# A change to a kernel

A Trainium2 kernel in Tile. Each change is traced through the code before it is run; then its result is given, and at the end why.

## The inputs

From the reference program:

~~~python
D_MODEL = 1024
BATCH = 1
SEQ = 256
DEPTH = 2
PLE_DIM = 256
N_EVEN = (DEPTH + 1) // 2
N_ODD = DEPTH // 2
DA_HEADS = 4
DA_HEAD_DIM = 64
DA_V_DIM = 2 * DA_HEAD_DIM
DA_QK_WIDTH = DA_HEADS * 2 * DA_HEAD_DIM
DA_WIDTH = DA_HEADS * DA_V_DIM
ROPE_THETA = 500000.0
ROT_DIM = DA_HEAD_DIM // 4
Q_BLOCK = 128
SC_WIDTH = 512
SC_WIDTH_CONV = 3
EVEN_IN_WIDTH = 3 * DA_QK_WIDTH // 2 * 2 // 2 * 0 + DA_QK_WIDTH * 2 + DA_WIDTH + 3 * SC_WIDTH
GM_WIDTH = D_MODEL
GM_GROUPS = 8
GM_GROUP_CH = GM_WIDTH // GM_GROUPS
GM_CHUNK = 128
D_FF = 2816
N_EXPERTS = 8
TOP_K = 2
MOE_BLOCK = 256
RMS_EPS = 1e-6
LN_EPS = 1e-5
HEAD_DIM = 64
D_MIX = D_MODEL
N_MIXERS = 4
N_GROUP_HEADS = D_MIX // (N_MIXERS * HEAD_DIM)
QB = 128
NEG = -1e30
TINY = 1e-30
BIG = 1e9
SWA_HEADS = N_GROUP_HEADS
SWA_KV_HEADS = 2
SWA_WINDOW = 128
MLA_HEADS = N_GROUP_HEADS
MLA_Q_RANK = 3 * D_MODEL // 16
MLA_KV_RANK = D_MODEL // 8
MLA_NOPE = 64
MLA_ROPE = 32
MLA_V = 64
ROPE_THETA_2 = 10000.0
NSA_CMP_LEN = 32
def setup_inputs(seed=0):
    out = dict(first_inputs(seed))
    for name, value in second_inputs(seed + 1).items():
        if name != "x":
            out[name + "_2"] = value
    return out
def setup_inputs(seed=0):
    import zlib
    import numpy as np
    out = dict(_drawn_inputs(seed))
    spreads = {}
    factors = {'ln_ple': 3.44,
     'c_ln_b': 4.944,
     'norm_mix_g_2': 8.0,
     'norm_mlp_g_2': 4.542,
     'b_ada_2': 2.674,
     'swa_sinks_2': 28.112,
     'mla_q_norm_g_2': 8.0,
     'mla_kv_norm_g_2': 8.0,
     'nsa_cmp_pos_k_2': 8.0,
     'nsa_cmp_pos_v_2': 31.15,
     'nsa_cmp_k_w1_2': 4.334,
     'nsa_cmp_k_w2_2': 4.198,
     'final_norm_g_2': 8.293}
    for name, (base, spread) in spreads.items():
        noise = np.random.default_rng([zlib.crc32(name.encode()), seed]).standard_normal(out[name].shape)
        drawn = base * np.exp(spread * noise) if base else spread * noise
        out[name] = jnp.asarray(drawn.astype(out[name].dtype))
    for name, factor in factors.items():
        out[name] = (out[name] * factor).astype(out[name].dtype)
    return out
~~~

## The kernel

This version passes the check below. Parts that the changes do not touch are left out, as marked.

~~~python
import contextlib
import math
import concourse.bass as bass
import concourse.tile as tile
from concourse import mybir
F32 = mybir.dt.float32
F32R = mybir.dt.float32r
BF = mybir.dt.bfloat16
I32 = mybir.dt.int32
U32 = mybir.dt.uint32
AF = mybir.ActivationFunctionType
OP = mybir.AluOpType
AX = mybir.AxisListType
PSUM = bass.MemoryType.PSUM
T = 256
# ... lines 16 to 139 left out
class Prog:
# ... lines 141 to 147 left out
    def pool(self, name, bufs=1, **k):
# ... lines 149 to 151 left out
    def psum(self, tag, name, shape=(128, 512), dt=F32):
        if tag not in self.banks:
            tag = "ac"
# ... lines 155 to 158 left out
    def ac(self, name, shape=(128, 512), dt=F32):
        return self.psum("ac", name, shape, dt)
# ... lines 161 to 164 left out
    def after(self, *ins):
        with contextlib.ExitStack() as st:
            for i in ins:
                st.enter_context(self.tc.issue_after(i.ins))
            yield
    def add(self, gen, follows=False):
# ... lines 171 to 200 left out
        self.at = []
# ... lines 202 to 251 left out
    def half(self, raw):
# ... lines 253 to 255 left out
        with self.after(*self.hold):
            self.halved = (nc.scalar.activation(hi, raw, AF.Copy),
# ... lines 258 to 296 left out
    def hilo(self, hi, lo, src):
        self.nc.scalar.activation(hi, src, AF.Copy)
# ... lines 299 to 313 left out
    def mmT(self, ps, w, x, j, nk=KD, start=True, m=128):
# ... lines 315 to 318 left out
        for k in range(nk):
            for p, q in ((whi, xhi), (whi, xlo), (wlo, xhi)):
                nc.tensor.matmul(ps, p[:, k, j:j + m], q[:, k, :], start=start and n == 0, stop=n == 3 * nk - 1,
                                 skip_group_check=True)
                n += 1
    def mmX(self, ps, x, w, tb, c0=0, nc_=256):
# ... lines 325 to 328 left out
        t = slice(128 * tb, 128 * tb + 128)
        for k in range(KD):
            for p, q in ((xhi, whi), (xhi, wlo), (xlo, whi)):
                nc.tensor.matmul(ps, p[:, k, t], q[:, k, c0:c0 + nc_], start=n == 0, stop=n == 3 * KD - 1,
                                 skip_group_check=True)
                n += 1
    def mmT2(self, pss, w, x, cs, shared=True, m=(128, 128)):
# ... lines 336 to 338 left out
        for k in range(KD):
            for n, (ps, c) in enumerate(zip(pss, cs)):
                for i, (p, q) in enumerate(((whi, xhi), (wlo, xhi), (whi, xlo))):
                    nc.tensor.matmul(ps, p[:, k, c:c + m[n]], q[:, k, :], start=k == i == 0 and not (n and shared),
                                     stop=k == KD - 1 and i == 2, skip_group_check=True)
    def mmX2(self, ps, x, w):
# ... lines 345 to 347 left out
        for k in range(KD):
            for b in range(2):
                t = slice(128 * b, 128 * b + 128)
                for i, (p, q) in enumerate(((xhi, whi), (xhi, wlo), (xlo, whi))):
                    nc.tensor.matmul(ps[:, b], p[:, k, t], q[:, k], start=k == i == 0 and not b,
                                     stop=k == KD - 1 and i == 2, skip_group_check=True)
    def xt(self, name, n=T):
        return self.p_x.tile([128, KD, n], F32R, tag="X", name=name)
    def out_pair(self, i, h):
# ... lines 357 to 359 left out
        ps = self.ac("oTp", (128, 2, 2, 128))
        for j in range(2):
            nc.vector.tensor_scalar(hg[:, j], h[:, j], g[:, 2 * i + j:2 * i + j + 1], None, op0=OP.mult)
            for b in range(2):
                nc.tensor.transpose(ps[:, b, j], hg[:, j, 128 * b:128 * b + 128], self.ident)
# ... lines 365 to 464 left out
    def spread(self, rc):
        nc = self.nc
        dg = self.p_s.tile([128, 2, 128], F32, tag="diag", name="diag")
        ps = self.psum("st", "rsp", (128, T))
        for b in range(2):
            d = nc.vector.tensor_scalar(dg[:, b], self.ident, rc[:, b:b + 1], None, op0=OP.mult)
            nc.tensor.matmul(ps[:, 128 * b:128 * b + 128], self.ones, dg[:, b], start=True, stop=True)
        r = self.p_s.tile([128, T], F32, tag="nr", name="nr", bufs=2)
        a = nc.scalar.activation(r, ps, AF.Copy)
# ... lines 474 to 478 left out
    def finish(self, i, ps, gate=None):
# ... lines 480 to 503 left out
    def ffn(self, nf, up, dkey, nxt, gate=None):
        acc = [self.ac(f"y{i}", (128, 2, T)) for i in range(4)]
        G = {}
        def down(f):
# ... lines 508 to 513 left out
            for dt in range(KD):
                ps = acc[dt // 2][:, dt % 2]
                n = 0
                for k in range(2):
                    for p, q in ((whi, ghi), (whi, glo), (wlo, ghi)):
                        self.nc.tensor.matmul(ps, p[:, k, 128 * dt:128 * dt + 128], q[:, k, :],
                                              start=f == 0 and n == 0 and dt % 2 == 0, stop=last and n == 5,
                                              skip_group_check=True)
# ... lines 522 to 533 left out
        ghi = self.p_ph.tile([128, 2, T], F32R, tag="ghi", name="ghi", bufs=2)
        glo = self.p_ph.tile([128, 2, T], F32R, tag="glo", name="glo", bufs=2)
        return ghi, glo
    def setup(self):
        nc, a = self.nc, self.a
        self.p_c = self.pool("const")
        self.home(self.pool("raw", 2 * self.nraw), self.nraw)
        self.p_hi = self.pool("hi", 2 * self.look + 2)
        self.p_lo = self.pool("lo", 2 * self.look + 2)
        for pool, tag in ((self.p_hi, "hi"), (self.p_lo, "lo")):
            self.home(pool, self.look + 1, tag, lambda i: self.i_get > self.i_three + 1 and i < self.i_raw2 - 6)
            self.homes[-1]["all"] = self.look + 1
        self.p_s = self.pool("small", 2)
        self.p_x = self.pool("x", 4)
        self.pm = self.pool("pm", 1, space=PSUM)
    def setup2(self):
        nc, a, c = self.nc, self.a, self.p_c
        self.hT = c.tile([128, KD, T], F32, name="hT")
        for i in range(4):
            nc.sync.dma_start(self.hT[:, 2 * i:2 * i + 2], a["xT"][:, 2 * i:2 * i + 2])
        self.sv = c.tile([128, 224], F32, name="sv_sb")
        nc.scalar.dma_start(self.sv, a["vec"])
        self._load(nc.scalar)
        self.svo = dict(VEC)
        self.bada = self.sv[:, 128:224]
        self.fill()
        self.ones = c.tile([128, 128], F32, name="ones")
        nc.vector.memset(self.ones, 1.0)
        self.eps_rms = c.tile([128, 1], F32, name="eps_rms")
        nc.vector.memset(self.eps_rms, RMS_EPS)
        t = self.p_ph.tile([128, 1], F32, name="t0")
        nc.scalar.activation(t, self.eps_rms, AF.Identity)
        self.eps_ln = c.tile([128, 1], F32, name="eps_ln")
        nc.vector.memset(self.eps_ln, LN_EPS)
        jp = self.p_ph.tile([128, 128], F32, name="jp")
        nc.gpsimd.iota(jp, pattern=[[-1, 128]], base=0, channel_multiplier=1, allow_small_or_imprecise_dtypes=True)
        self.ident = c.tile([128, 128], F32, name="ident")
        nc.vector.tensor_scalar(self.ident, jp, 0.0, None, op0=OP.is_equal)
        self.identr = c.tile([128, 128], F32R, name="identr")
        nc.vector.tensor_scalar(self.identr, jp, 0.0, None, op0=OP.is_equal)
        self.begin_x(self.col("ln_mix", 0))
        hl, last = [], ()
        for i in range(4):
            with self.after(*last):
                last = self.prep_x(i, self.hT[:, 2 * i:2 * i + 2])
            if i < 2:
                with self.after(*last):
                    hl.append(self.half(self.raws[0][i]))
                last = self.halved
        with self.after(*last):
            self._split(hl)
            self.pump()
        with self.after(*self.halved):
            for i in range(4):
                last = self.prep_r(i, self.hT[:, 2 * i:2 * i + 2], False)
        self.first = last
    def tables(self):
        nc, c = self.nc, self.p_c
        dn = c.tile([128, 384], F32, name="dn")
        nc.gpsimd.iota(dn[:, :128], pattern=[[-1, 128]], base=0, channel_multiplier=1,
                       allow_small_or_imprecise_dtypes=True)
        nc.gpsimd.iota(dn[:, 128:], pattern=[[-1, 256]], base=128, channel_multiplier=1,
                       allow_small_or_imprecise_dtypes=True)
        self.dn = dn
        self.mb = c.tile([128, 384], F32, name="mb")
        nc.vector.tensor_scalar(self.mb, dn, 0.0, -BIG, op0=OP.is_lt, op1=OP.mult)
        nc.vector.tensor_sub(dn, dn, self.mb)
    def col(self, nm, l=0, n=8):
        o = self.svo[nm] + l * n
        return self.sv[:, o:o + n]
    def late_consts(self):
        nc, c = self.nc, self.p_c
        self.dsw = c.tile([128, 384], F32, name="dsw")
        nc.vector.tensor_scalar(self.dsw, self.dn, 128.0, BIG, op0=OP.is_ge, op1=OP.mult)
        nc.vector.tensor_add(self.dsw, self.dsw, self.dn)
        self.dcm = c.tile([128, 2, 16], F32, name="dcm")
        nc.gpsimd.iota(self.dcm, pattern=[[128, 2], [-16, 16]], base=-31, channel_multiplier=1,
                       allow_small_or_imprecise_dtypes=True)
        t = c.tile([128, 2, 16], F32, name="dcm_t")
        nc.vector.tensor_scalar(t, self.dcm, 0.0, BIG, op0=OP.is_lt, op1=OP.mult)
# ... lines 614 to 619 stand in the diff
        self.qsc = c.tile([128, 6], F32, name="qsc")
        for s0 in range(3):
            for h in range(4):
                nc.gpsimd.memset(self.qsc[64 * (h % 2):64 * (h % 2) + 64, 2 * s0 + h // 2:2 * s0 + h // 2 + 1],
                                 0.125 / SLOPES[3 * h + s0])
        pi = c.tile([128, 2], F32, name="posb")
        nc.gpsimd.iota(pi, pattern=[[128, 2]], base=0, channel_multiplier=1, allow_small_or_imprecise_dtypes=True)
        self.ropeB = self.rope_tables(pi, FREQ_B, "B")
    def rope_tables(self, pos, freqs, nm):
        nc, c = self.nc, self.p_c
        n = len(freqs)
        fr = self.p_s.tile([128, n], F32, tag="rfr", name="rfr", bufs=1)
        for i, f in enumerate(freqs):
            nc.gpsimd.memset(fr[:, i:i + 1], f)
        ang = self.p_s.tile([128, 2, 16], F32, tag="rang", name="rang", bufs=1)[:, :, :n]
        k = self.p_s.tile([128, 2, 16], F32, tag="rk", name="rk", bufs=1)[:, :, :n]
        ki = self.p_s.tile([128, 2, 16], I32, tag="rki", name="rki", bufs=1)[:, :, :n]
        for b in range(2):
            nc.vector.tensor_scalar(ang[:, b], fr, pos[:, b:b + 1], None, op0=OP.mult)
        nc.vector.tensor_scalar(ki, ang, 1.0 / (2 * math.pi), None, op0=OP.mult)
        nc.vector.tensor_copy(k, ki)
        c1 = 6.28125
        c2 = 0.0019350051879882812
        c3 = 2 * math.pi - c1 - c2
        for cc in (c1, c2, c3):
            nc.vector.scalar_tensor_tensor(ang, k, -cc, ang, op0=OP.mult, op1=OP.add)
        nc.vector.tensor_scalar(k, ang, math.pi, -2 * math.pi, op0=OP.is_gt, op1=OP.mult)
        nc.vector.tensor_add(ang, ang, k)
        nc.vector.tensor_scalar(k, ang, -math.pi, 2 * math.pi, op0=OP.is_lt, op1=OP.mult)
        nc.vector.tensor_add(ang, ang, k)
        nc.vector.tensor_scalar(ang, ang, 3.14159, -3.14159, op0=OP.min, op1=OP.max)
        cos = c.tile([128, 2, n], F32, name="cos" + nm)
        sin = c.tile([128, 2, n], F32, name="sin" + nm)
        nc.scalar.activation(sin, ang, AF.Sin)
        nc.scalar.activation(cos, ang, AF.Sin, scale=0.5)
        nc.vector.tensor_mul(cos, cos, cos)
        nc.vector.tensor_scalar(cos, cos, -2.0, 1.0, op0=OP.mult, op1=OP.add)
        return cos, sin
    def rope(self, t1, t2, cos, sin, shape, pool, nm):
        nc = self.nc
        u = [pool.tile(list(shape), F32, tag=f"{nm}{i}", name=f"{nm}{i}") for i in range(4)]
        nc.vector.tensor_mul(u[0], t1, cos)
        nc.vector.tensor_mul(u[1], t2, sin)
        nc.vector.tensor_mul(u[2], t2, cos)
        nc.vector.tensor_mul(u[3], t1, sin)
        nc.vector.tensor_sub(t1, u[0], u[1])
        nc.vector.tensor_add(t2, u[2], u[3])
    def ple_proj(self, l):
        nc, a = self.nc, self.a
        pt, hi, lo = self.pt
        w = self.get(("pple", l))
        self.hilo(hi, lo, pt)
        pp = self.big("pp", [128, KD, T])
        for i in range(4):
            ps = self.ac("pps", (128, 2, T))
            for j in range(2):
                self.mmT(ps[:, j], w, (hi, lo), 128 * (2 * i + j), nk=2)
            self.nc.scalar.activation(pp[:, 2 * i:2 * i + 2], ps, AF.Copy)
        return pp
    def ple(self, l, nxt):
        nc = self.nc
        p = self.p_ph
        pt = p.tile([128, 2, T], F32, name="pt")
        nc.scalar.dma_start(pt, self.a["pT"][l])
        self.pt = (pt, p.tile([128, 2, T], F32R, name="pThi"), p.tile([128, 2, T], F32R, name="pTlo"))
        pp = self.ple_proj(l)
        x = self.nx[0:2]
        for i in range(4):
            w = self.get(("gple", l, i))
            if i == 3:
                self.pump()
            ps = self.mm("pg", (128, 2, T))
            if i:
                for j in range(2):
                    self.mmT(ps[:, j], w, x, 128 * j)
            else:
                self.mmT2([ps[:, 0], ps[:, 1]], w, x, (0, 128))
                self.get_r()
                self.begin_x(*nxt)
            sg = self.p_ph.tile([128, 2, T], F32, tag="sg", name="sg", bufs=2)
# ... lines 700 to 707 left out
    def ada_init(self):
# ... lines 709 to 714 left out
        nc.vector.tensor_reduce(self.csel, self.ident.rearrange("p (g c) -> p c g", c=8), axis=AX.X, op=OP.add)
    def ada(self, pool, l):
# ... lines 717 to 719 left out
        for k0 in range(0, 64, 2):
            if k0:
                yield
# ... lines 723 to 730 left out
        ps = self.psum("st", "adaps", (128, 6, 8))
# ... lines 732 to 738 left out
    def da_mixer(self):
# ... lines 740 to 762 left out
        wait = []
# ... lines 764 to 792 left out
        def trans(h):
            ps = self.ac("qkT", (128, 512))
            for c0 in (0, 512):
                for b in range(2):
                    nc.tensor.transpose(ps[:, c0 // 2 + 128 * b:c0 // 2 + 128 * b + 128],
                                        qk[:, b, c0 + 128 * h:c0 + 128 * h + 128], self.ident)
            nc.scalar.activation(qp[0:64, h, 0], ps[0:64, 0:256], AF.Copy)
            nc.scalar.activation(qp[64:128, h, 1], ps[64:128, 0:256], AF.Copy)
# ... lines 801 to 836 left out
    def da_norm(self, i, oA, xhi, xlo):
        nc, p = self.nc, self.p_ph
        while len([h for h in oA if h // 2 == i]) < 2:
            yield
# ... lines 841 to 848 left out
        yield
        ps = self.ac("onT", (128, 2, T))
        for h in (0, 1):
            o = oA[2 * i + h]
            for b in range(2):
                nc.vector.tensor_scalar(o[:, b], o[:, b], r[:, 2 * h + b:2 * h + b + 1], None, op0=OP.mult)
                nc.tensor.transpose(ps[:, h, 128 * b:128 * b + 128], o[:, b], self.ident)
        sl = slice(2 * i, 2 * i + 2)
# ... lines 857 to 859 left out
    def da_tables(self, posi, posf, lpt, lpp, lsum):
# ... lines 861 to 864 left out
        nc.vector.tensor_reduce(lsum, lpp, axis=AX.X, op=OP.add)
# ... lines 866 to 876 left out
    def softmax(self, s, ps, op, dist, scale, nm, sm, sink=None):
        nc = self.nc
        for b, sl in ((0, slice(0, 128)), (1, slice(128, 384))):
# ... lines 880 to 887 left out
    def ptrans(self, e, nm):
        nc = self.nc
        ps = self.psum("pT", "pTp", (128, 384))
        for i, (c, o) in enumerate(((0, 0), (128, 128), (256, 256))):
            nc.tensor.transpose(ps[:, o:o + 128], e[:, c:c + 128], self.ident)
        return ps
    def da_head(self, h, qp, kT, v, oA):
        nc, p = self.nc, self.p_ph
        S = []
# ... lines 897 to 900 left out
        yield
# ... lines 902 to 908 left out
        yield
        nc.vector.reciprocal(sm, sm)
        nc.vector.tensor_scalar(sm[:, 1], sm[:, 1], self.nlam, None, op0=OP.mult)
        for b, sl in ((0, slice(0, 128)), (1, slice(128, 384))):
# ... lines 913 to 915 left out
        yield
        ps = self.ptrans(E[0], "w")
        pt = p.tile([128, 384], F32, tag="pt", name="pt", bufs=2)
        nc.scalar.activation(pt, ps, AF.Copy)
        yield
        o = self.psum("oT", "oT", (128, 2, 128))
        hs = slice(128 * h, 128 * h + 128)
# ... lines 923 to 926 left out
        nc.scalar.activation(oA[h], o, AF.Copy)
    def gm_consts(self):
# ... lines 929 to 933 left out
        nc.vector.scalar_tensor_tensor(tri, self.dn[:, 0:128], 1e20, self.ident, op0=OP.is_ge, op1=OP.add)
# ... lines 935 to 943 left out
    def gm_mixer(self):
# ... lines 945 to 950 left out
        sums = p.tile([128, 2, 4], F32, name="lns")
# ... lines 952 to 967 left out
        def ln():
            mu = p.tile([128, 2], F32, name="lnmu")
            nc.vector.tensor_reduce(mu, sums, axis=AX.X, op=OP.add)
# ... lines 971 to 977 left out
            yield
            for tb in range(2):
# ... lines 980 to 982 left out
                yield
# ... lines 984 to 994 left out
        for i in range(4):
            ps = self.ac("vs", (128, 2, 2, 128))
# ... lines 997 to 1008 left out
    def moe(self, nxt):
# ... lines 1010 to 1027 left out
        def rows(s, b, q, f):
            ps = self.ac("xtp", (128, 512), F32R)
# ... lines 1030 to 1033 left out
        def act(out, ps):
            return nc.scalar.activation(out, ps, AF.Copy)
# ... lines 1036 to 1048 left out
        for b in range(2):
            nc.tensor.transpose(lp[:, b], lgs[:, 128 * b:128 * b + 128], self.ident[:NE, :NE])
# ... lines 1051 to 1084 left out
        nc.vector.tensor_reduce(place, w8, axis=AX.X, op=OP.add)
# ... lines 1086 to 1088 left out
        def placed(out, x):
            nc.vector.tensor_mul(w8, Pm, x[:, None, :].to_broadcast(sq))
            return nc.vector.tensor_reduce(out, w8, axis=AX.X, op=OP.add)
# ... lines 1092 to 1100 left out
        nc.vector.tensor_reduce(ovm, over, axis=AX.X, op=OP.max)
# ... lines 1102 to 1145 left out
        def slotsT(S, es, ghl, z=""):
# ... lines 1147 to 1154 left out
            nc.vector.tensor_reduce(gs, pg, axis=AX.X, op=OP.add)
            for n0 in range(0, m, 2):
                n1 = min(n0 + 2, m)
                ps = self.ac("STp", (128, 2, T), F32R)
# ... lines 1159 to 1167 left out
        def gather(e):
            S = slots((e,)) if e else first
            last = [None, None]
            g = self.p_x.tile([128, 2, KD, 128], F32R, tag="X", name="xg")
            for i in range(2):
                for s in range(2):
                    ps = self.psum("ac" if s or e else "mm", "xgp", (128, 4, 128))
# ... lines 1175 to 1179 left out
                    if s:
                        last[0] = nc.scalar.activation(o, ps, AF.Copy)
                    else:
                        last[1] = nc.vector.tensor_copy(o, ps)
                    yield
# ... lines 1185 to 1190 left out
        def gather_plain():
            g = self.big("xs", [128, KD, NE - NL, 64])
            for e0 in range(NL, NE, 3):
# ... lines 1194 to 1196 left out
                yield
                for k in range(KD):
                    ps = self.ac("xgp", (128, n, 64))
# ... lines 1200 to 1204 left out
                    if k % 2:
                        nc.scalar.activation(o, ps, AF.Copy)
                        yield
# ... lines 1208 to 1217 left out
        def up(e, f, prev):
            n = 512 if f < 5 else 256
            H = []
            for nm in ("m1", "m3"):
# ... lines 1222 to 1225 left out
                if e < NL:
                    g = xg[e]
                    for key in up_keys(nm, e, f):
                        whi, wlo = self.get(key)
                        for k in range(whi.shape[1]):
                            for s, w in ((0, whi), (0, wlo), (1, whi)):
                                nc.tensor.matmul(ps[:, :n], g[s][:, m // 3], w[:, k], start=m == 0,
                                                 stop=m == 23, skip_group_check=True)
                                m += 1
                        self.tick()
                else:
# ... lines 1237 to 1239 left out
                    for h in range(2):
                        for key in keys[2 * h:2 * h + 2]:
                            w[key[2] % 2, key[3]] = self.get(key)
                        for k in range(4 * h, 4 * h + 4):
                            for q in range(2):
# ... lines 1245 to 1247 left out
                                nc.tensor.matmul(ps[64 * q:64 * q + 64, :c], g[:, k], x[:, kk], start=k == 0,
                                                 stop=k == KD - 1, skip_group_check=True)
# ... lines 1250 to 1255 left out
            for z, c in ((slice(0, 128), n),) if e < NL or f < 2 else ((slice(0, 64), 512), (slice(64, 128), 256)):
# ... lines 1257 to 1260 left out
        def gtrans(e, f):
            t = G.pop((e, f))
            ps = self.psum("gT", "gTp", (128, 4, 128))
            if e < NL:
                nf = 4 if f < 5 else 2
                for j in range(nf):
                    nc.tensor.transpose(ps[:, j], t[:, 128 * j:128 * j + 128], self.ident)
# ... lines 1268 to 1273 left out
            for j in range(4):
                c = 128 if f < 2 or j < 2 else 64
                nc.tensor.transpose(ps[:, j, :c], t[:c, 128 * j:128 * j + 128], self.ident[:c, :c])
# ... lines 1277 to 1282 left out
        def down(e, f):
            if e < NL:
# ... lines 1285 to 1287 left out
                for h, key in enumerate(down_keys(e, f)):
                    whi, wlo = self.get(key)
                    for q in range(2):
                        for k in range(2):
                            kk = 2 * h + k
                            for i, (l, r) in enumerate(((hi, whi), (hi, wlo), (lo, whi))):
                                nc.tensor.matmul(Y[e][q], l[:, kk], r[:, k, 512 * q:512 * q + 512],
                                                 start=f == 0 and h == 0 and k == 0 and i == 0,
                                                 stop=f == 5 and k == 1 and i == 2, skip_group_check=True)
# ... lines 1297 to 1301 left out
            for key in down_keys(e, f):
                w = self.get(key)
                n = key[2] % 2
                for k in range(2):
                    kk = 2 * key[3] + k
                    for q in range(2):
                        nc.tensor.matmul(Y[e][64 * q:64 * q + 64], gt[:, kk, 64 * n:64 * n + 64],
                                         w[:, k, 512 * q:512 * q + 512], start=key[2] == 0 and kk == 0,
                                         stop=key[2] == 5 and k == 1, skip_group_check=True)
                self.done()
                self.tick()
        def combine(e):
# ... lines 1314 to 1317 left out
            for q in range(2):
                sl = slice(512 * q, 512 * q + 512)
# ... lines 1320 to 1322 left out
            yield
            for i in range(4):
                ps = self.ac("sc", (128, 2, T))
# ... lines 1326 to 1331 left out
                yield
        def combine_plain(e):
# ... lines 1334 to 1337 left out
            yield
            for i in range(2):
                P = [self.ac("sc", (128, 2, T)) for _ in range(2)]
                for j in range(2):
                    c = 256 * i + 128 * j
                    for q in range(2):
                        z = slice(64 * q, 64 * q + 64)
# ... lines 1345 to 1353 left out
                yield
# ... lines 1355 to 1377 left out
    def moe_rest(self, xtk, cni, slots, slotsT, ghl):
# ... lines 1379 to 1381 left out
        with tc.If(n > 128):
            xg = [p.tile([128, 4, 128], F32, tag="gtl", name="xg2", bufs=2) for _ in range(2)]
            W = [self.p_x.tile([128, 2048], F32, tag="X", name="w2") for _ in range(2)]
# ... lines 1385 to 1400 left out
            for e, off in [(e, 128) for e in range(NL)] + [(e, o) for e in range(NL, NE) for o in (64, 192)]:
                S = slots((e,), off)
                ST, gs = slotsT(S, (e,), ghl)
                P = [self.ac("P20"), self.ac("P21")]
# ... lines 1405 to 1413 left out
                for f in range(6):
# ... lines 1415 to 1426 left out
                    for j in range(n // 128):
                        nc.tensor.transpose(gT[:, j], t[:, 128 * j:128 * j + 128], self.ident)
                    nc.vector.tensor_copy(tt[:, :n // 128], gT[:, :n // 128])
                    for h in range(n // 256):
                        w = load(("m2", e, f, h))
                        for q in range(2):
                            for k in range(2):
                                nc.tensor.matmul(Y[q], tt[:, 2 * h + k], w[:, k, 512 * q:512 * q + 512],
                                                 start=f == 0 and h == 0 and k == 0, stop=f == 5 and k == 1,
                                                 skip_group_check=True)
# ... lines 1437 to 1463 left out
    def group(self, ps, w, x, c0, m, bias, half=None):
# ... lines 1465 to 1468 left out
        t = self.p_ph.tile([128, T], F32, tag="zt", name="zt", bufs=3)
# ... lines 1470 to 1472 left out
    def mix2(self, l):
# ... lines 1474 to 1501 left out
        def put(out, tb, rows=slice(0, 128), scale=1.0, cols=slice(0, T), b=None):
            t, b0 = tb
            nc.scalar.activation(out, t[rows, cols], AF.Identity, bias=(b0 if b is None else b)[rows], scale=scale)
        def transposed(z, m, out, row0=0):
            ps = self.ac("zT", (128, 2, 128))
            for b in range(2):
                nc.tensor.transpose(ps[:, b, :m], z[row0:row0 + m, 128 * b:128 * b + 128],
                                    self.ident[row0:row0 + m, row0:row0 + m])
            nc.vector.tensor_copy(out, ps[:, :, :m])
        def values(nm, tb, m=128):
# ... lines 1512 to 1514 left out
            yield o
# ... lines 1516 to 1523 left out
        put(m1[:108], z1, slice(0, 108))
        gl = p.tile([128, 2, 12], F32, name="gl")
        kpe = p.tile([128, 2, 32], F32, name="kpe")
        ps = self.ac("z1T", (128, 2, 44))
        for b in range(2):
            nc.tensor.transpose(ps[:, b], m1[64:108, 128 * b:128 * b + 128], self.ident[64:108, 64:108])
# ... lines 1530 to 1545 left out
        def twice(tb, nm):
            t, b = tb
            r = [p.tile([128, T], F32, tag="kd", name=f"{nm}{i}", bufs=4) for i in range(2)]
            for i in range(2):
                d, o = slice(64 * i, 64 * i + 64), slice(64 - 64 * i, 128 - 64 * i)
# ... lines 1551 to 1560 left out
        for i, nm in enumerate("kv"):
            t = p.tile([128, T], F32, name="c" + nm + "2")
            d = slice(64 * i, 64 * i + 64)
# ... lines 1564 to 1607 left out
    def pair(self, po, kt, i, q, k, v, dist, slopes, ahi, alo, sinks=None, gates=None, part=(True, True), scale=None):
        nc, p = self.nc, self.p_ph
        S = [self.psum(t, "S", (128, 384)) for t in ("S", "mm")]
# ... lines 1611 to 1613 left out
        yield
# ... lines 1615 to 1629 left out
        yield
        nc.vector.reciprocal(sm, sm)
        for n in range(2):
            if gates is not None:
                nc.vector.tensor_mul(sm[:, n], sm[:, n], gates[n])
            for b, sl in ((0, slice(0, 128)), (1, slice(128, 384))):
                nc.vector.tensor_scalar(s[n][:, sl], s[n][:, sl], sm[:, n, b:b + 1], None, op0=OP.mult)
        yield
        pt = []
        for n in range(2):
            pp = self.ptrans(s[n], "w")
            pt.append(p.tile([128, 384], F32, tag="pt", name="pt", bufs=4))
            nc.scalar.activation(pt[n], pp, AF.Copy)
        yield
        def pv(o):
            for n in range(2):
                nc.tensor.matmul(o[n], v[n][:, 0], pt[n][:, 0:256], start=part[0], stop=False, skip_group_check=True)
            for n in range(2):
                nc.tensor.matmul(o[n][:, 128:256], v[n][:, 1], pt[n][:, 256:384], start=False, stop=part[1],
                                 skip_group_check=True)
        self.pv_out(po, kt + i, ahi, alo, part, pv)
    def pv_out(self, po, kk, ahi, alo, part, f):
        if part[0]:
            po[kk] = self.psum("oT", "oT", (128, T))
        o = po[kk]
        f((o[0:64], o[64:128]))
        if part[1]:
            self.hilo(ahi[:, kk], alo[:, kk], o)
    def cmp_pair(self, po, i, q, slopes, ahi, alo, gates):
        nc, p = self.nc, self.p_ph
        assert self.compressed
        S = [self.psum(t, "Sc", (128, 2, 16)) for t in ("S", "mm")]
        for b in range(2):
            for n in range(2):
                nc.tensor.matmul(S[n][:, b, :15], q[n][:, 128 * b:128 * b + 128], self.kcmp[64 * n:64 * n + 64, :15],
                                 start=True, stop=True)
        yield
        s = p.tile([128, 2, 2, 16], F32, tag="cs", name="cs", bufs=3)
        sv = s[:, :, :, :15]
        nm = p.tile([128, 2, 2], F32, tag="nm", name="nm", bufs=4)
        sm = p.tile([128, 2, 2], F32, tag="sm", name="sm", bufs=4)
        for n in range(2):
            nc.vector.tensor_sub(sv[:, n], S[n][:, :, :15], self.dcm[:, :, :15])
            nc.vector.tensor_scalar(sv[:, n], sv[:, n], slopes[n], None, op0=OP.mult)
        nc.vector.tensor_reduce(nm, sv, axis=AX.X, op=OP.max, negate=True)
        for n in range(2):
            for b in range(2):
                nc.scalar.activation(sv[:, n, b], sv[:, n, b], AF.Exp, bias=nm[:, n, b:b + 1],
                                     accum_out=sm[:, n, b:b + 1])
        yield
        nc.vector.reciprocal(sm, sm)
        for n in range(2):
            nc.vector.tensor_mul(sm[:, n], sm[:, n], gates[n])
            nc.vector.tensor_mul(sm[:, n], sm[:, n], self.cval)
            for b in range(2):
                nc.vector.tensor_scalar(sv[:, n, b], sv[:, n, b], sm[:, n, b:b + 1], None, op0=OP.mult)
        yield
        pp = self.psum("pT", "cTp", (16, 2, T))
        for n in range(2):
            for b in range(2):
                nc.tensor.transpose(pp[:15, n, 128 * b:128 * b + 128], sv[:, n, b], self.ident)
        pt = p.tile([16, 2, T], F32, tag="cpt", name="cpt", bufs=1)
        nc.scalar.activation(pt[:15], pp[:15], AF.Copy)
        yield
        def pv(o):
            for n in range(2):
                nc.tensor.matmul(o[n], self.vcmp[:15], pt[:15, n], start=False, stop=True, skip_group_check=True)
        self.pv_out(po, 4 + i, ahi, alo, (False, True), pv)
    def compress(self, l, cc, p):
        nc, sw = self.nc, self.sw
        self.kcmp = p.tile([128, 16], F32, name="kcmp")
        self.vcmp = p.tile([16, 64], F32, name="vcmp")
        for x in "kv":
            w1 = self.big("cw1" + x, [128, 16, 128])
            nc.scalar.dma_start(w1, self.a["cw1" + x][l])
            pos = sw["pos" + x]
            blk = p.tile([128, 16, 16], F32, tag="cpt", name="blk", bufs=1)
            c = cc[x]
            for j in range(2):
                src = c[:, 16 * j:16 * j + 240].rearrange("p (n j i) -> p j n i", j=8, i=2)[:, :, :, 0]
# ... lines 1710 to 1718 stand in the diff
            nc.vector.tensor_mul(u[:, :15], hT[:, :15], hT[:, :15])
            nc.vector.tensor_scalar(u[:, :15], u[:, :15], 0.044715, 1.0, op0=OP.mult, op1=OP.add)
            nc.vector.tensor_mul(u[:, :15], u[:, :15], hT[:, :15])
            nc.vector.tensor_scalar(u[:, :15], u[:, :15], -2.0 * math.sqrt(2.0 / math.pi), 80.0, op0=OP.mult,
                                    op1=OP.min)
            nc.scalar.activation(u[:, :15], u[:, :15], AF.Exp)
            nc.vector.tensor_scalar(u[:, :15], u[:, :15], 1.0, None, op0=OP.add)
            nc.vector.reciprocal(u[:, :15], u[:, :15])
            nc.vector.tensor_mul(hT[:, :15], hT[:, :15], u[:, :15])
            yield
            po = self.ac("cmo", (128, 64))
            if x == "k":
                nc.tensor.matmul(po[:, :15], sw["w2k"].rearrange("p a b -> p (a b)"), hT[:, :15], start=True, stop=True)
                nc.vector.tensor_copy(self.kcmp[:, :15], po[:, :15])
            else:
                nc.tensor.matmul(po[:15], hT[:, :15], sw["w2v"], start=True, stop=True)
                nc.vector.tensor_copy(self.vcmp[:15], po[:15])
                self.compressed = True
            yield
    def mla_pre(self, l, m0, m1, mk_, kpe, ahi, alo):
        nc, sw, p = self.nc, self.sw, self.p_ph
        sq = [self.p_s.tile([128, 2, T], F32, tag="sq0", name="msq", bufs=3)[:, 0] for _ in range(3)]
        for q, m, n in zip(sq, (m0, m1, mk_), (128, 64, 128)):
            nc.scalar.activation(q[:n], m[:n], AF.Square)
        gq = self.col("mla_q_norm_g_2", l, 2)
        nc.vector.tensor_scalar(m0, m0, gq[:, 0:1], None, op0=OP.mult)
        nc.vector.tensor_scalar(m1[:64], m1[:64], gq[:64, 1:2], None, op0=OP.mult)
        nc.vector.tensor_scalar(mk_, mk_, self.col("mla_kv_norm_g_2", l, 1), None, op0=OP.mult)
        yield
        ps = self.ac("mss", (128, 2, 2))
        for b in range(2):
            s = slice(128 * b, 128 * b + 128)
            nc.tensor.matmul(ps[:, 0, b:b + 1], sq[0][:, s], self.ones[:, 0:1], start=True, stop=False)
            nc.tensor.matmul(ps[:, 0, b:b + 1], sq[1][:64, s], self.ones[:64, 0:1], start=False, stop=True)
            nc.tensor.matmul(ps[:, 1, b:b + 1], sq[2][:, s], self.ones[:, 0:1], start=True, stop=True)
        ss = p.tile([128, 2, 2], F32, name="mss")
        nc.vector.tensor_scalar(ss[:, 0], ps[:, 0], 128.0 / 192.0, None, op0=OP.mult)
        nc.vector.tensor_copy(ss[:, 1], ps[:, 1])
        r = p.tile([128, 2, 2], F32, name="mr")
        self.rsqrt(r.rearrange("p a b -> p (a b)"), ss.rearrange("p a b -> p (a b)"), 1.0 / 128, RMS_EPS)
        yield
        qm = p.tile([128, 2, 4, 96], F32, name="qm")
        km = p.tile([128, 2, 4, 96], F32, name="km")
        vm = p.tile([128, 2, 4, 64], F32, name="vm")
        for b in range(2):
            s = slice(128 * b, 128 * b + 128)
            ps = self.ac("qm", (128, 384))
            nc.tensor.matmul(ps, m0[:, s], sw["uqa"], start=True, stop=False)
            nc.tensor.matmul(ps, m1[:64, s], sw["uqb"], start=False, stop=True)
            pk = self.ac("kvm", (128, 4, 128))
            nc.tensor.matmul(pk, mk_[:, s], sw["ukv"], start=True, stop=True)
            yield
            nc.vector.tensor_scalar(qm[:, b].rearrange("p h d -> p (h d)"), ps, r[:, 0, b:b + 1], None, op0=OP.mult)
            nc.vector.tensor_scalar(km[:, b, :, 0:64], pk[:, :, 0:64], r[:, 1, b:b + 1], None, op0=OP.mult)
            nc.scalar.activation(vm[:, b], pk[:, :, 64:128], AF.Identity, scale=r[:, 1, b:b + 1])
            yield
        cos, sin = self.ropeB
        cb4 = cos[:, :, None, :].to_broadcast([128, 2, 4, 16])
        sb4 = sin[:, :, None, :].to_broadcast([128, 2, 4, 16])
        self.rope(qm[:, :, :, 64:80], qm[:, :, :, 80:96], cb4, sb4, (128, 2, 4, 16), p, "rb")
        self.rope(kpe[:, :, 0:16], kpe[:, :, 16:32], cos, sin, (128, 2, 16), p, "rc")
        nc.vector.tensor_copy(km[:, :, :, 64:96], kpe[:, :, None, :].to_broadcast([128, 2, 4, 32]))
        yield
        qk = self.big("mqk", [96, 4, 512])
        for h in range(4):
            ps = self.ac("mqT", (128, 512))
            for b in range(2):
                nc.tensor.transpose(ps[:96, 128 * b:128 * b + 128], qm[:, b, h], self.ident)
                nc.tensor.transpose(ps[:96, 256 + 128 * b:256 + 128 * b + 128], km[:, b, h], self.ident)
            nc.scalar.activation(qk[:, h], ps[:96], AF.Copy)
            if h % 2:
                yield
        po = {}
        self.add_first([self.pair(po, 2, i, [qk[:, h, 0:256] for h in hs], [qk[:, h, 256:512] for h in hs],
                                  [vm[:, :, h] for h in hs], self.mb, None, ahi, alo, scale=96.0 ** -0.5)
                        for i, hs in enumerate(((0, 1), (2, 3)))])
    def mod_in(self, l, half):
        mod = self.mod[l]
        o = 24 * half
        g = self.p_c.tile([128, 8], F32, name=f"G{l}{half}")
# ... lines 1799 to 1853 left out
    def phase(self, name, nbig, **banks):
        tp = self.tc.tile_pool
        with tp(name="ph_" + name, bufs=1, reuse_waits="tile") as p, \
# ... lines 1857 to 1859 left out
            self.banks = dict(mm=3, st=1, ac=4)
            self.banks.update(banks)
            yield
    @contextlib.contextmanager
    def more_raw(self, name, side, n):
        with self.tc.tile_pool(name=name, bufs=2 * n, side=side, reuse_waits="tile") as pool:
            h = self.home(pool, n, ok=lambda i: i < self.i_raw2)
            yield
            assert h["free"] == n
        self.homes.remove(h)
    def build(self):
# ... lines 1871 to 1897 left out
        with self.more_raw("raw3", "left", 2), self.phase("moe", 1, Y=2, ac=2):
# ... lines 1899 to 1904 left out
        for l in range(2):
            with self.phase(f"m{l}", 2, S=1, oT=1, ac=2):
# ... lines 1907 to 1919 left out
def tables(inputs):
# ... lines 1921 to 1923 left out
        for row in np.asarray(inputs[nm]).reshape(2 if nm in ("mla_q_norm_g_2", "mla_kv_norm_g_2") else 1, -1):
# ... lines 1925 to 1929 left out
    r = {
# ... lines 1931 to 1937 left out
        "cc": np.repeat(inputs["c_2"][0].reshape(64, 16).T, 8, axis=0),
# ... lines 1939 to 1964 left out
~~~

## The check

Each version is built for the chip and then run in the instruction-level simulator with its race detector on. The run must end, and the outputs must be finite and agree with the reference within bounds. A version can fail by a data race, a semaphore race, a deadlock, NaN or inf, wrong values, a read of memory that it has not written, or a refusal by the build. The simulator fills memory that was never written with NaN and refuses most reads of bytes that still belong to an earlier tile. Tile gives a tile its slot at its first write; tiles of one tag take their slots in the order in which the code first writes them, while other ready work may be reordered; a deadlock over slots is found when the kernel is built. The race detector takes semaphore waits and drains, with what follows from them, as order. Queue order serves between TensorE's matmuls and transposes, except in the row-tile case below; on another engine it does not order a compute instruction's write after an earlier compute instruction's read, whatever the distance. It also counts as data races, when nothing orders them, two engines on one PSUM bank and 32-partition quadrant, reads included; two matmuls from different row tiles of one tiling mode into one bank and quadrant; and two Pool instructions in which different Q7 cores both read or both write the same 16 partitions, the cores being counted from each operand's start partition. A wait on an engine's compute instruction covers its earlier compute instructions. Most reads of SBUF or PSUM bytes last written under another tensor's name are refused, padding included.

## Change 1, to the kernel above

~~~diff
--- before.py
+++ after.py
@@ -614,6 +614,8 @@
         self.cval = c.tile([128, 2], F32, name="cval")
         nc.vector.tensor_scalar(self.cval, self.dcm[:, :, 0], 0.0, None, op0=OP.is_ge)
         nc.vector.tensor_add(self.dcm, self.dcm, t)
+        self.sel4 = c.tile([128, 32], F32, name="sel4")
+        nc.vector.tensor_reduce(self.sel4, self.ident.rearrange("p (j n) -> p n j", n=32), axis=AX.X, op=OP.add)
         self.sinks = c.tile([128, 8], F32, name="sinks")
         s = self.a["swa_sinks_2"]
         nc.scalar.dma_start(self.sinks, bass.AP(tensor=s.tensor, offset=s.offset, ap=[[0, 128], [1, 8]]))
@@ -1710,9 +1712,22 @@
                 nc.vector.tensor_tensor(blk[:, 8 * j:8 * j + 8, :15], src,
                                         pos[:, 8 * j:8 * j + 8, None].to_broadcast([128, 8, 15]), op=OP.add)
             yield
-            ps = self.ac("cmh", (128, 16))
+            ps = self.ac("cmh", (128, 256))
             for j in range(16):
-                nc.tensor.matmul(ps[:, :15], w1[:, j], blk[:, j, :15], start=j == 0, stop=j == 15)
+                o = slice(32 * (j % 4), 32 * (j % 4) + 15)
+                nc.tensor.matmul(ps[o, 0:128], blk[:, j, :15], w1[:, j], start=j < 4, stop=j >= 12,
+                                 skip_group_check=True)
+            hq = p.tile([128, T], F32, tag="zt", name="hq", bufs=3)
+            nc.gpsimd.memset(hq[:, 0:128], 0.0)
+            for j in range(4):
+                o = slice(32 * j, 32 * j + 15)
+                if j % 2:
+                    nc.scalar.activation(hq[o, 0:128], ps[o, 0:128], AF.Copy)
+                else:
+                    nc.vector.tensor_copy(hq[o, 0:128], ps[o, 0:128])
+            yield
+            ps = ps[:, 128:144]
+            nc.tensor.matmul(ps[:, :15], hq[:, 0:128], self.sel4[:, :15], start=True, stop=True)
             hT = p.tile([128, 16], F32, name="chid", tag="chid", bufs=1)
             u = p.tile([128, 16], F32, tag="chu", name="chu", bufs=1)
             nc.scalar.activation(hT[:, :15], ps[:, :15], AF.Copy)
~~~

### Trace

1. The diff, hunk by hunk.
- Hunk 1, `late_consts`: new const tile `sel4` [128, 32] F32, written by a VectorE `tensor_reduce` over a rearranged `self.ident`.
- Hunk 2, `compress`: `cmh` grows from (128, 16) to (128, 256) under tag "ac". The 16 matmuls swap operands and write partitions `32*(j%4)` to `+15`, columns 0:128, with new `start`/`stop` flags. A new tile `hq` [128, T] takes tag "zt", bufs=3. A GpSimd memset, four PSUM copies (VectorE, ScalarE) and a `yield` follow. One matmul with `sel4` then writes `ps[:, 128:143]`.

2. `sel4`. `"p (j n) -> p n j", n=32` gives j = 4 and a view [128, 32, 4]. The innermost axis is j, so `sel4[p, n] = sum_j ident[p, 32j+n]`, which is 1 when p % 32 == n. The output [128, 32] matches. Partitions come from dim 0, and the steps inside the row are 1 and 32 elements. `ident` is written in `setup2`. On VectorE the previous instruction is `tensor_add(self.dcm, ...)`, which shares no bytes with it. Is `sel4` written before `compress` reads it? The calls in `build` are left out. `late_consts` also makes `qsc`, `dcm` and `ropeB` for the same mixer, which points to a call ahead of `mix2`. The growth is 128 bytes per partition.

3. PSUM size. 256 fp32 columns are 1 KiB per partition, half of a 2 KiB bank. PSUM tiles are padded to a bank, so the bank count is unchanged.

4. The 16 matmuls. A matmul computes `lhsT.T @ rhs`. `blk[:, j, :15]` is K=128, M=15, and `w1[:, j]` is K=128, N=128, so the output is [15, 128], matching `ps[o, 0:128]`.
- j=0: partitions 0:15, start.
- j=1: 32:47, start. j=2: 64:79, start. j=3: 96:111, start.
- j=4: 0:15, accumulate.
- j=9: 32:47, accumulate.
- j=15: 96:111, stop.

`blk[:, :, :15]` is written in full by the two `tensor_tensor` trips (rows 0:8 and 8:16). Column 15 is not read.

5. Does one group's `start` clear another's bits? The Trainium skill, "PSUM — Partial Sum Buffer", states that a first matmul clears the written-bits of the whole bank only on the 32-partition quadrants it writes, and that groups in different quadrants of one bank are independent. M=15 covers one quadrant. j=1 clears quadrant 1 only and leaves the bits from j=0 in quadrant 0. Quadrant q therefore holds the sum of j = q, q+4, q+8, q+12. The page warns that the bits are also set on the unwritten partitions 15..31 of each quadrant, over stale data. No matmul without `start` names those partitions, so that trap stays shut.

6. Is output start partition 96 legal? The Trainium skill, "TensorE: Matmul & The Clock Gate", lists column tile positions 0/32/64/96, taken from the output's start partition, and reports a measured 4×4 packing. The same page carries a warning in its XBUS note that quadrant 3 of one bus table has a hardware bug and is not supported. That note concerns `xbus_sel`, which the page says moved off the matmul on trn2. The stated tile-position rule admits 96. This leaves some risk of a build refusal for j = 3, 7, 11, 15.

7. Row tiles. All 16 matmuls read operands from partition 0 with K=128, so they share one row tile and differ only in column tile. The check counts only different row tiles as a race, and queue order serves here.

8. Who writes `hq` before it is read? The memset covers `hq[:, 0:128]` on all 128 partitions under the name `hq`. The copies then overwrite rows 0:15, 32:47, 64:79, 96:111. The final matmul reads `hq[:, 0:128]` only. Rows 15..31 of each quadrant hold 0.0, so no NaN meets a zero of `sel4`. Columns 128:256 are neither written nor read. The memset targets SBUF, which GpSimd may write. It spans 128 partitions from partition 0, so each Q7 core writes its own 16. The second trip ("v") takes another `hq` with the same core mapping. Memset before copy is a write-after-write on one tile across engines, and Tile emits that wait.

9. The four copies. j=0 and j=2 run on VectorE (quadrants 0, 2). j=1 and j=3 run on ScalarE (quadrants 1, 3). Each has one PSUM input, an fp32 SBUF output and equal start partitions of 0, 32, 64 or 96. They read only the 15 partitions that matmuls wrote. Could the copy of quadrant 0, whose group ends at j=12, overlap j=13..15? Those write quadrants 1 to 3, so no bank × quadrant is shared. Tile also serializes same-bank pairs of two engines within one tensor.

10. The final matmul. `hq[:, 0:128]` is K=128, M=128, and `sel4[:, :15]` is N=15. `out[m, n] = sum_p hq[p, m] * sel4[p, n] = sum_q hq[32q+n, m]`. With step 5 this equals `sum_j sum_k blk[k, j, n] * w1[k, j, m]`, the value the removed loop produced as `w1[:, j].T @ blk[:, j, :15]`. Only the order of the fp32 additions differs. It writes all four quadrants of the bank that the copies read. Is that ordered? It reads `hq`, which all four copies write, so it waits for their completion. `start=True` clears bits across the bank, and all groups have ended by then. `ps = ps[:, 128:144]` rebinds the name, so the unchanged `activation(hT[:, :15], ps[:, :15], AF.Copy)` reads columns 128:143, exactly those written. The removed block carried the wait from matmul to activation, which remains.

11. Slots of "ac". The phase has `ac=2`. `cmh` now lives across a `yield`, and other generators allocate "ac" tiles in that gap. Can a cycle form? Suppose tiles A and B are first written in the gap. A takes the second slot, and B needs `cmh` or A released. The rest of `cmh` needs `hq`, `sel4` and `hT`, no further "ac" slot, and ready work may be reordered ahead of B's first write. `hT` ("chid", bufs=1) is released by the `cmo` matmul of the earlier trip, and that `cmo` tile is written before this trip's `cmh`. The printed lines show no cycle. The rest of the body of `psum` and the interleaving of the generators are left out.

12. Slots of "zt". `group` uses this tag with the same shape and bufs=3, in `self.p_ph`. If `p` is that pool, `hq` shares the three slots and adds no space. Otherwise it adds 3 KiB, and the total cannot be formed. `hq` needs a free slot at the memset while `cmh` is held. A deadlock could come from three live `zt` tiles whose readers wait on "ac" behind `cmh`. The lifetimes of those tiles in `mix2` are left out.

13. Weighing. No certain fault was found: flags, initialisation, indices and ordering all close. The possible faults rank as a build refusal of output partition 96 (step 6), then a slot deadlock over "ac" or "zt" (steps 11, 12). The riskiest new access is the read of all 128 partitions of `hq` by the final matmul, closed by `nc.gpsimd.memset(hq[:, 0:128], 0.0)`. The forecast is that the version passes.

Verdict before the run: it passes the check (chance of passing: 66 in 100).

### Result

The version passed the check. It also gave the right result on a Trainium2 chip.

## Why change 1 passed

A near version failed with a data race:

~~~text
PsumBankConflict: PSUM bank conflict (core 0): PE WRITE(cmh_15335) and the earlier PE WRITE(cmh_15335) both use PSUM bank 5, partitions 0-31, and nothing orders them: the earlier instruction is PE instruction #6259 and engine PE is only synchronized with PE instructions through #6233. PSUM collision: two Tensor Engine matmuls from different row tiles (stationary operands at SBUF partitions 0 and 32, tiling mode 32x128) write the same PSUM bank quadrant (partitions 0-127 and 0-127) without ordering. The PE array runs different row tiles of one tiling mode concurrently; on trn2 this is NRT error 1004 (PSUM_COLLISION) at 4 or more fp32 columns per matmul and silently wrong sums at 1-2 columns.
[cut]
~~~

From that version to this one:

~~~diff
--- before.py
+++ after.py
@@ -615,4 +615,6 @@
         nc.vector.tensor_scalar(self.cval, self.dcm[:, :, 0], 0.0, None, op0=OP.is_ge)
         nc.vector.tensor_add(self.dcm, self.dcm, t)
+        self.sel4 = c.tile([128, 32], F32, name="sel4")
+        nc.vector.tensor_reduce(self.sel4, self.ident.rearrange("p (j n) -> p n j", n=32), axis=AX.X, op=OP.add)
         self.sinks = c.tile([128, 8], F32, name="sinks")
         s = self.a["swa_sinks_2"]
@@ -1717,4 +1719,5 @@
                                  skip_group_check=True)
             hq = p.tile([128, T], F32, tag="zt", name="hq", bufs=3)
+            nc.gpsimd.memset(hq[:, 0:128], 0.0)
             for j in range(4):
                 o = slice(32 * j, 32 * j + 15)
@@ -1725,7 +1728,5 @@
             yield
             ps = ps[:, 128:144]
-            for j in range(4):
-                o = slice(32 * j, 32 * j + 15)
-                nc.tensor.matmul(ps[:, :15], hq[o, 0:128], self.ident[o, o], start=j == 0, stop=j == 3)
+            nc.tensor.matmul(ps[:, :15], hq[:, 0:128], self.sel4[:, :15], start=True, stop=True)
             hT = p.tile([128, 16], F32, name="chid", tag="chid", bufs=1)
             u = p.tile([128, 16], F32, tag="chu", name="chu", bufs=1)
~~~

The exposed place is the sum of the four partial results, which lie in `hq` at partitions 0, 32, 64 and 96. The near version added them with four matmuls on `hq[o, 0:128]` and `self.ident[o, o]`, each with K=15 and a different start partition, all into `ps[:, :15]`. The message names that pattern: two PE writes to `cmh_15335` in bank 5, stationary operands at SBUF partitions 0 and 32, tiling mode 32x128. These are trips j=0 and j=1 of that loop, whose stationary operands `hq[o, 0:128]` start at partitions 0 and 32.

The rule comes from the message and from the Trainium skill, "PSUM — Partial Sum Buffer": different row tiles of one tiling mode must not write one bank and quadrant without synchronization; queue order is not enough. No chip run of the near version is shown.

This version issues one matmul, `nc.tensor.matmul(ps[:, :15], hq[:, 0:128], self.sel4[:, :15], start=True, stop=True)`, with K=128 from partition 0, so no second row tile exists. `sel4[p, n]` is 1 where p % 32 == n and adds the four quadrants. That matmul also reads rows 15 to 31 of each quadrant, which no copy writes; `nc.gpsimd.memset(hq[:, 0:128], 0.0)` supplies them. No run of the single matmul without the memset is shown. The 16 earlier matmuls read from partition 0 and differ only in column tile.

The trace in hindsight. The forecast was right. Steps 7, 8 and 10 decided it: one row tile for the 16 matmuls, the memset under the name `hq`, and the single K=128 matmul with `sel4`. Step 7 applied the row-tile rule to the 16 matmuls and did not state it for the final one, where the near version broke. The passed check, which includes the build, settles the doubts on output partition 96 (step 6) and on slots of "ac" and "zt" (steps 11, 12); the chip run confirms partition 96. Steps 2, 11 and 12 rested on left-out lines: the call order in `build`, the interleaving of the generators, and the lifetimes of `zt` tiles.

To carry over. When partial sums held in different 32-partition quadrants are added on TensorE, check the start partition and K of every matmul into one bank and quadrant, since different row tiles of one tiling mode collide there when nothing orders them. If one K=128 matmul with a selector does the sum, check who writes the gap partitions it reads.
